# A change to a kernel

A Trainium2 kernel in Tile for eight cores. Each change is traced through the code before it is run; then its result is given, and at the end why.

## The inputs

From the reference program:

~~~python
D_MODEL = 1024
BATCH = 1
SEQ = 512
DEPTH = 1
MEM_LEN = 256
MOBA_HEADS = 8
MOBA_HEAD_DIM = 64
MOBA_BLOCK = 256
MOBA_TOPK = 3
FOX_HEADS = 8
FOX_HEAD_DIM = 64
MEM_HEADS = 4
MEM_HEAD_DIM = 128
Q_BLOCK = 128
ROPE_THETA = 500000.0
ROPE_FRACTION_DIV = 4
N_BRANCHES = 3
D_FF = ((-((-8 * D_MODEL) // 3)) + 255) // 256 * 256
NORM_EPS = 1e-6
MOBA_WIDTH = MOBA_HEADS * MOBA_HEAD_DIM
FOX_WIDTH = FOX_HEADS * FOX_HEAD_DIM
MEM_WIDTH = MEM_HEADS * MEM_HEAD_DIM
IN_SIZES = (MOBA_WIDTH,) * 3 + (FOX_WIDTH,) * 3 + (FOX_HEADS, MEM_WIDTH) + (D_MODEL,) * N_BRANCHES
D_IN = sum(IN_SIZES)
kernel_name = "hybrid_moba_fox_memory_layer"
_drawn_inputs = setup_float32
def setup_float32(seed: int = 0) -> dict:
    key = jax.random.key(0)
    ks = jax.random.split(key, 24)
    L = DEPTH
    def normal(k, shape, scale):
        return jax.random.normal(k, shape, jnp.float32) * scale
    def gain(k, shape):
        return 1.0 + 0.1 * jax.random.normal(k, shape, jnp.float32)
    return {
        "x": normal(ks[0], (BATCH, SEQ, D_MODEL), 1.0),
        "mem": normal(ks[1], (BATCH, MEM_LEN, D_MODEL), 1.0),
        "g_mix": gain(ks[2], (L, D_MODEL)),
        "w_in": normal(ks[3], (L, D_MODEL, D_IN), D_MODEL ** -0.5),
        "b_forget": 4.0 + 0.5 * jax.random.normal(ks[4], (L, FOX_HEADS), jnp.float32),
        "g_q_moba": gain(ks[5], (L, MOBA_HEAD_DIM)),
        "g_k_moba": gain(ks[6], (L, MOBA_HEAD_DIM)),
        "g_q_fox": gain(ks[7], (L, FOX_HEAD_DIM)),
        "g_k_fox": gain(ks[8], (L, FOX_HEAD_DIM)),
        "g_q_mem": gain(ks[9], (L, MEM_HEAD_DIM)),
        "g_k_mem": gain(ks[10], (L, MEM_HEAD_DIM)),
        "g_mem": gain(ks[11], (L, D_MODEL)),
        "w_mem_kv": normal(ks[12], (L, D_MODEL, 2 * MEM_WIDTH), D_MODEL ** -0.5),
        "w_br_moba": normal(ks[13], (L, MOBA_WIDTH, D_MODEL), MOBA_WIDTH ** -0.5),
        "w_br_fox": normal(ks[14], (L, FOX_WIDTH, D_MODEL), FOX_WIDTH ** -0.5),
        "w_br_mem": normal(ks[15], (L, MEM_WIDTH, D_MODEL), MEM_WIDTH ** -0.5),
        "w_out": normal(ks[16], (L, D_MODEL, D_MODEL), D_MODEL ** -0.5),
        "g_ffn": gain(ks[17], (L, D_MODEL)),
        "w_gate": normal(ks[18], (L, D_MODEL, D_FF), D_MODEL ** -0.5),
        "w_up": normal(ks[19], (L, D_MODEL, D_FF), D_MODEL ** -0.5),
        "w_down": normal(ks[20], (L, D_FF, D_MODEL), D_FF ** -0.5),
    }
def setup_float32(seed=0):
    import zlib
    import numpy as np
    out = dict(_drawn_inputs(seed))
    spreads = {}
    factors = {'g_q_moba': 5.983,
     'g_k_moba': 5.891,
     'g_q_fox': 4.584,
     'g_k_fox': 4.977,
     'g_q_mem': 8.0,
     'g_k_mem': 8.0,
     'g_mem': 6.234}
    for name, (base, spread) in spreads.items():
        noise = np.random.default_rng([zlib.crc32(name.encode()), seed]).standard_normal(out[name].shape)
        drawn = base * np.exp(spread * noise) if base else spread * noise
        out[name] = jnp.asarray(drawn.astype(out[name].dtype))
    for name, factor in factors.items():
        out[name] = (out[name] * factor).astype(out[name].dtype)
    return out
def setup_inputs():
    return {k: jnp.asarray(v).astype(jnp.bfloat16) for k, v in setup_float32(0).items()}
~~~

## The kernel

This version passes the check below.

~~~python
from contextlib import ExitStack
import ml_dtypes
import numpy as np
from concourse import mybir, bass
bf = mybir.dt.bfloat16
f32 = mybir.dt.float32
AF = mybir.ActivationFunctionType
OP = mybir.AluOpType
AX = mybir.AxisListType
G = [list(range(8))]
ALL = ("core_a", "core_b", "hbm")
EPS = 1e-6
def input_shard_spec():
    return {
        "w_br_moba": (None, None, ALL),
        "w_br_fox": (None, None, ALL),
        "w_br_mem": (None, None, ALL),
        "w_out": (None, None, ALL),
        "w_gate": (None, None, ALL),
        "w_up": (None, None, ALL),
        "w_down": (None, ALL, None),
    }
def kernel(tc, ins, outs):
    _body(tc, ins, outs)
def _body(tc, ins, outs):
    nc = tc.nc
    V, S, P, T = nc.vector, nc.scalar, nc.gpsimd, nc.tensor
    x, mem, w = ins["x"], ins["mem"], ins["w_in"]
    out = outs[0]
    S.preload_act_table_set("natural_log_exp_and_others")
    def after(a, *bs):
        for b in bs:
            tc.add_manual_dep(a.ins, b.ins.name, mybir.DependencyInfo(mybir.DependencyClass.NoSync, mybir.DependencyReason.DATA),
                              reason="engine order")
    ii = np.arange(128)
    cb = np.zeros((128, 5, 128), np.float32)
    cb[:, 0] = np.eye(128)
    cb[:, 1] = (ii[:, None] <= ii[None, :]) * -1.0
    cb[:, 2] = -1.0
    cb[:, 3] = (ii[None, :] > ii[:, None]) * -1e30
    cb[:, 4] = 2 * np.eye(128)
    inv = 1.0 / (500000.0 ** (np.arange(8) * 2.0 / 16))
    ang = (np.arange(512)[:, None] * inv[None, :])
    cf = np.zeros((128, 2, 4, 16), np.float32)
    for t in range(4):
        a = ang[t * 128:(t + 1) * 128]
        cf[:, 0, t] = np.concatenate([np.cos(a), np.cos(a)], 1)
        cf[:, 1, t] = np.concatenate([np.sin(a), -np.sin(a)], 1)
    cbd = nc.inline_tensor(cb.reshape(128, 640).astype(ml_dtypes.bfloat16))
    cfd = nc.inline_tensor(cf.reshape(128, 128))
    es = ExitStack()
    sb = es.enter_context(tc.sbuf_pool(name="sb", bufs=1))
    wk = es.enter_context(tc.sbuf_pool(name="wk", bufs=2))
    w1 = es.enter_context(tc.sbuf_pool(name="w1", bufs=1))
    banks = [es.enter_context(tc.psum_pool(name=f"bank{i}", bufs=1)) for i in range(8)]
    def bank(i, shape, dt=f32):
        return banks[i].tile(shape, dt, name=f"b{i}", tag="b")
    yall = [sb.tile([128, 8, 256], bf, name=f"yall{c}") for c in range(2)]
    ycall = sb.tile([128, 8, 256], bf, name="ycall")
    mall = [sb.tile([128, 8, 128], bf, name=f"ma{c}") for c in range(4)]
    x2all = [sb.tile([128, 8, 128], bf, name=f"xa{c}") for c in range(4)]
    drs = [sb.tile([128, 8, 128], bf, name=f"dr{rt}") for rt in range(4)]
    fas = [sb.tile([128, 8, 128], bf, name=f"fa{rt}") for rt in range(4)]
    every = [*yall, ycall, *mall, *x2all, *drs, *fas]
    cc = es.enter_context(tc.collective(replica_groups=G, shared_outs=[e[:] for e in every], sems=len(every)))
    left = list(cc.sems)
    def bcast(dst, src, pat, kind="repeat"):
        r = left.pop(0)
        inc = cc.remote_dma_broadcast_einops(dst, src, remote_sem=r, **{kind: pat})
        cc.wait_inc(r, inc, acquire=[dst])
    idt = sb.tile([128, 128], bf, name="idt")
    S.dma_start(out=idt[:], in_=cbd[:, 0:128])
    cbt = sb.tile([128, 4, 128], bf, name="cbt")
    idb, tri, triones, msk, id2 = idt[:], cbt[:, 0, :], cbt[:, 0:2, :], cbt[:, 2, :], cbt[:, 3, :]
    m1 = cbt[:, 1, :]
    xs = [sb.tile([128, 1024], bf, name=f"xs{t}") for t in range(4)]
    ms = [sb.tile([128, 1024], bf, name=f"ms{t}") for t in range(2)]
    wq = sb.tile([128, 8, 386], bf, name="wq")
    V.memset(wq[:, :, 385:386], 0.0)
    wmk = sb.tile([128, 8, 128], bf, name="wmk")
    wmv = sb.tile([128, 8, 128], bf, name="wmv")
    wc = sb.tile([128, 8, 128], bf, name="wc")
    def cols(src, o, n):
        return src[0, :, bass.ds(o, n)].rearrange("(k p) c -> p k c", p=128)
    def load_x(t):
        nc.sync.dma_start(out=xs[t][:], in_=x[0, 128 * t:128 * t + 128, :])
    def load_m(t):
        nc.sync.dma_start(out=ms[t][:], in_=mem[0, 128 * t:128 * t + 128, :])
    load_x(0)
    load_x(1)
    pid = nc.sync.partition_id()
    pidv = nc.vector.partition_id()
    h2 = pid // 2
    for b in range(2):
        for j in range(3):
            nc.sync.dma_start(out=wq[:, :, (1 - b) * 192 + j * 64:(1 - b) * 192 + j * 64 + 64],
                              in_=cols(w, pid * 64 + (b * 3 + j) * 512, 64))
        if b == 0:
            nc.sync.dma_start(out=wq[:, :, 384:385], in_=cols(w, pid + 3072, 1))
    load_x(2)
    load_x(3)
    bfo = sb.tile([128, 1], bf, name="bfo")
    nc.sync.dma_start(out=bfo[:], in_=ins["b_forget"][0:1, bass.ds(pid, 1)].to_broadcast([128, 1]))
    cft = sb.tile([128, 2, 4, 16], f32, name="cft")
    nc.sync.dma_start(out=cft[:].rearrange("p a b c -> p (a b c)"), in_=cfd[:, :])
    grope = sb.tile([128, 2, 16], bf, name="grope")
    nc.sync.dma_start(out=grope[:, 0, :], in_=ins["g_q_moba"][0:1, 0:16].to_broadcast([128, 16]))
    nc.sync.dma_start(out=grope[:, 1, :], in_=ins["g_k_moba"][0:1, 0:16].to_broadcast([128, 16]))
    gmemb = sb.tile([128, 2, 128], bf, name="gmemb")
    nc.sync.dma_start(out=gmemb[:, 0, :], in_=ins["g_q_mem"][0:1, :].to_broadcast([128, 128]))
    nc.sync.dma_start(out=gmemb[:, 1, :], in_=ins["g_k_mem"][0:1, :].to_broadcast([128, 128]))
    nc.sync.dma_start(out=wmk[:], in_=cols(ins["w_mem_kv"], h2 * 128, 128))
    nc.sync.dma_start(out=cbt[:].rearrange("p a b -> p (a b)"), in_=cbd[:, 128:640])
    load_m(0)
    load_m(1)
    nc.sync.dma_start(out=wc[:], in_=cols(w, h2 * 128 + 3080, 128))
    nc.sync.dma_start(out=wmv[:], in_=cols(ins["w_mem_kv"], h2 * 128 + 512, 128))
    grA = sb.tile([16, 128], bf, name="grA")
    S.dma_start(out=grA[0:8, :], in_=ins["g_mix"][0].rearrange("(k p) -> k p", p=128))
    S.dma_start(out=grA[8:16, :], in_=ins["g_mem"][0].rearrange("(k p) -> k p", p=128))
    grB = sb.tile([10, 128], bf, name="grB")
    P.dma_start(out=grB[0:1, 64:128], in_=ins["g_q_moba"][0:1, :])
    P.dma_start(out=grB[0:1, 0:64], in_=ins["g_q_fox"][0:1, :])
    P.dma_start(out=grB[1:2, 64:128], in_=ins["g_k_moba"][0:1, :])
    P.dma_start(out=grB[1:2, 0:64], in_=ins["g_k_fox"][0:1, :])
    P.dma_start(out=grB[2:10, :], in_=ins["g_ffn"][0].rearrange("(k p) -> k p", p=128))
    wg = sb.tile([128, 8, 384], bf, name="wg")
    for b in range(3):
        nc.sync.dma_start(out=wg[:, :, b * 128:b * 128 + 128],
                          in_=w[0, :, bass.ds(pid * 128 + 3592 + 1024 * b, 128)].rearrange("(k p) c -> p k c", p=128))
    wbr = sb.tile([128, 8, 128], bf, name="wbr")
    nc.sync.dma_start(out=wbr[64:128], in_=ins["w_br_moba"][0].rearrange("(r d) c -> d r c", d=64))
    nc.sync.dma_start(out=wbr[0:64], in_=ins["w_br_fox"][0].rearrange("(r d) c -> d r c", d=64))
    wbc = sb.tile([128, 4, 128], bf, name="wbc")
    nc.sync.dma_start(out=wbc[:], in_=ins["w_br_mem"][0].rearrange("(r d) c -> d r c", d=128))
    xo = sb.tile([128, 4, 128], bf, name="xo")
    nc.sync.dma_start(out=xo[:], in_=x[0, :, bass.ds(pid * 128, 128)].rearrange("(t p) c -> p t c", p=128))
    wo = sb.tile([128, 8, 128], bf, name="wo")
    nc.sync.dma_start(out=wo[:], in_=ins["w_out"][0].rearrange("(r d) c -> d r c", d=128))
    wgu = sb.tile([128, 2, 8, 352], bf, name="wgu")
    nc.sync.dma_start(out=wgu[:, 0], in_=ins["w_gate"][0].rearrange("(k p) c -> p k c", p=128))
    nc.sync.dma_start(out=wgu[:, 1], in_=ins["w_up"][0].rearrange("(k p) c -> p k c", p=128))
    wdn = sb.tile([128, 3, 1024], bf, name="wdn")
    nc.sync.dma_start(out=wdn[:, 0:2, :], in_=ins["w_down"][0, 0:256, :].rearrange("(k p) c -> p k c", p=128))
    nc.sync.dma_start(out=wdn[0:96, 2, :], in_=ins["w_down"][0, 256:352, :])
    with tc.manual_schedule():
        wz = sb.tile([128, 512], bf, name="wz")
        V.memset(wz[:], 0.0)
        ones = sb.tile([128, 1], bf, name="ones")
        V.memset(ones[:], 1.0)
        sel = sb.tile([33, 128], bf, name="sel")
        V.memset(sel[:], 0.0)
        V.memset(sel[0:1, :], 1.0)
        V.memset(sel[32:33, :], 1.0)
        cka = sb.tile([33, 512], bf, name="cka")
        V.memset(cka[:], 0.0)
        halfp = sb.tile([128, 1], f32, name="halfp")
        V.memset(halfp[:], -0.5)
        epst = sb.tile([128, 1], f32, name="epst")
        V.memset(epst[:], EPS)
        one1 = sb.tile([128, 1], f32, name="one1")
        V.memset(one1[:], 1.0)
        def warm(n):
            d = bank(7, [128, 512])
            for _ in range(n):
                T.matmul(d[:], lhsT=wz[:, 0:128], rhs=wz[:], start=True, stop=True)
        warm(9)
        gT = sb.tile([128, 26], f32, name="gT")
        gps = bank(6, [128, 16], bf)
        T.transpose(gps[:], grA[:], idb[0:16, 0:16])
        V.tensor_copy(gT[:, 0:16], gps[:])
        gqk = sb.tile([128, 128], f32, name="gqk")
        ropeC = sb.tile([128, 4, 2, 16], f32, name="ropeC")
        ropeS = sb.tile([128, 4, 2, 16], f32, name="ropeS")
        gqc = sb.tile([128, 1], f32, name="gqc")
        gkc = sb.tile([128, 1], f32, name="gkc")
        stat = sb.tile([128, 8, 3], f32, name="stat")
        xT = sb.tile([128, 4, 8, 128], bf, name="xT")
        mT = sb.tile([128, 2, 8, 128], bf, name="mT")
        def stats(i, src):
            sq = w1.tile([128, 1024], bf, name="sqj")
            S.activation(sq[:], src, AF.Square, accum_out=stat[:, i, 0:1])
        def rstat(i, n):
            V.tensor_scalar(stat[:, i:i + n, 2], stat[:, i:i + n, 0], EPS / 1024, EPS * EPS, OP.mult, OP.add)
            S.activation(stat[:, i:i + n, 1], stat[:, i:i + n, 0], AF.Ln, bias=epst[:], scale=1.0 / 1024)
            S.activation(stat[:, i:i + n, 1], stat[:, i:i + n, 1], AF.Exp, scale=-0.5)
        tps = {}
        def transp(key, src, b):
            tps[key] = tp = bank(b, [128, 8, 128], bf)
            for k in range(8):
                T.transpose(tp[:, k, :], src[:, k * 128:k * 128 + 128], idb)
        qT = [sb.tile([128, 2, 128], bf, name=f"qT{t}") for t in range(2)]
        kT = sb.tile([128, 4, 128], bf, name="kT")
        vv = [sb.tile([128, 2, 64], bf, name=f"vv{t}") for t in range(4)]
        lfh = sb.tile([128, 4], bf, name="lfh")
        lfl = sb.tile([128, 4], bf, name="lfl")
        ymf = [sb.tile([128, 256], bf, name=f"ymf{c}") for c in range(2)]
        def heads(pj):
            return pj[:, 0:384].rearrange("p (b c) -> p b c", b=2)
        class Pair:
            def __init__(self, p):
                self.p = p
                self.pj = [None, None]
            def proj(self, i, ks=range(8)):
                if self.pj[i] is None:
                    self.pj[i] = bank(2 * self.p + i, [128, 512])
                for k in ks:
                    T.matmul(self.pj[i][:, 0:385], lhsT=xT[:, 2 * self.p + i, k, :], rhs=wq[:, k, 0:385],
                             start=(k == 0), stop=(k == 7))
            def norm_sq(self):
                self.sq = w1.tile([128, 2, 4, 64], f32, name="sqq")
                for i in range(2):
                    S.activation(self.sq[:, i].rearrange("p (b s) d -> p b (s d)", b=2), heads(self.pj[i])[:, :, 0:128], AF.Square)
            def norm_ss(self):
                p, pj = self.p, self.pj
                ps = slice(2 * p, 2 * p + 2)
                ss = wk.tile([128, 2, 4], f32, name="ss")
                V.tensor_reduce(ss[:].rearrange("p t a -> p (t a)"), self.sq[:].rearrange("p t a d -> p (t a) d"), axis=AX.X, op=OP.add)
                V.scalar_tensor_tensor(ss[:], ss[:], 1.0 / 64, stat[:, ps, 2].unsqueeze(2).to_broadcast([128, 2, 4]), OP.mult, OP.add)
                self.sc = wk.tile([128, 2, 4], f32, name="sc")
                S.activation(self.sc[:], ss[:], AF.Ln)
                S.activation(self.sc[:], self.sc[:], AF.Exp, scale=-0.5)
            def forget(self):
                p, pj = self.p, self.pj
                ps = slice(2 * p, 2 * p + 2)
                self.z = wk.tile([128, 2], f32, name="z")
                self.fa = wk.tile([128, 2], f32, name="fa")
                for i in range(2):
                    V.scalar_tensor_tensor(self.z[:, i:i + 1], pj[i][:, 384:385], stat[:, 2 * p + i, 1:2], bfo[:], OP.mult, OP.add)
                V.scalar_tensor_tensor(self.fa[:], self.z[:], -1.0, self.z[:], OP.mult, OP.min)
                S.activation(self.fa[:], self.fa[:], AF.Exp)
                S.activation(self.fa[:], self.fa[:], AF.Ln, bias=one1[:])
            def scale(self):
                p, pj, sc = self.p, self.pj, self.sc
                self.qk = qk = wk.tile([128, 2, 2, 2, 64], bf, name="qk")
                for i in range(2):
                    V.tensor_tensor(qk[:, i].rearrange("p s b d -> p b s d"),
                                    heads(pj[i])[:, :, 0:128].rearrange("p b (s d) -> p b s d", s=2),
                                    sc[:, i].rearrange("p (b s) -> p b s", b=2).unsqueeze(3).to_broadcast([128, 2, 2, 64]), OP.mult)
                ra = w1.tile([128, 2, 2, 2, 16], f32, name="ra")
                xr = qk[:, :, :, 1, 0:16]
                V.tensor_tensor(ra[:, 0], xr, ropeC[:, 2 * p:2 * p + 2], OP.mult)
                V.tensor_tensor(ra[:, 1], xr, ropeS[:, 2 * p:2 * p + 2], OP.mult)
                V.tensor_tensor(qk[:, :, :, 1, 0:8], ra[:, 0, :, :, 0:8], ra[:, 1, :, :, 8:16], OP.add)
                V.tensor_tensor(qk[:, :, :, 1, 8:16], ra[:, 0, :, :, 8:16], ra[:, 1, :, :, 0:8], OP.add)
            def lf(self):
                p, fa, z = self.p, self.fa, self.z
                V.scalar_tensor_tensor(fa[:], z[:], 0.0, fa[:], OP.min, OP.subtract)
                V.tensor_copy(lfh[:, 2 * p:2 * p + 2], fa[:])
                V.tensor_tensor(lfl[:, 2 * p:2 * p + 2], fa[:], lfh[:, 2 * p:2 * p + 2], OP.subtract)
            def vals(self):
                for i in range(2):
                    S.activation(vv[2 * self.p + i][:], heads(self.pj[i])[:, :, 128:192], AF.Copy, scale=stat[:, 2 * self.p + i, 1:2])
            def turn(self, bk, bq):
                p, qk = self.p, self.qk
                tk, tq = bank(bk, [128, 2, 128], bf), bank(bq, [128, 2, 128], bf)
                for s, d in ((1, tk), (0, tq)):
                    for i in range(2):
                        T.transpose(d[:, i, :], qk[:, i, s].rearrange("p b d -> p (b d)"), idb)
                V.tensor_scalar(kT[:, 2 * p:2 * p + 2, :], tk[:], gkc[:], None, OP.mult)
                S.activation(qT[p][:], tq[:], AF.Copy, scale=gqc[:])
            def cums(self, b):
                p = self.p
                ck = bank(b, [33, 2, 128])
                n = 0
                for t_ in range(2 * p + 2):
                    for l in (lfh, lfl):
                        lhs = l[:, t_:t_ + 1].to_broadcast([128, 33])
                        if t_ < 2 * p:
                            T.matmul(ck[:], lhsT=lhs, rhs=m1.unsqueeze(1).to_broadcast([128, 2, 128]), start=(n == 0), stop=False)
                        elif t_ == 2 * p:
                            T.matmul(ck[:], lhsT=lhs, rhs=triones, start=(n == 0), stop=False)
                        else:
                            T.matmul(ck[:, 1, :], lhsT=lhs, rhs=tri, start=False, stop=(l is lfl))
                        n += 1
                c0 = slice(256 * p, 256 * p + 256)
                ckf = ck[:].rearrange("p a b -> p (a b)")
                tb = wk.tile([33, 256], bf, name="tb")
                S.copy(tb[32:33], ckf[32:33])
                S.copy(cka[0:1, c0], ckf[0:1])
                V.tensor_tensor(cka[32:33, c0], ckf[32:33], tb[32:33], OP.subtract)
        class Attn:
            def __init__(self, t, *bs):
                self.t, self.n, self.bs = t, 128 * (t + 1), bs
                self.nm = w1.tile([128, 2], f32, name=f"nm{t}")
                self.rs = w1.tile([128, 2], f32, name=f"rs{t}")
                self.pr = sb.tile([128, 2, 128 * (t + 1)], bf, name=f"pr{t}")
                self.s = [None, None]
            def scores(self):
                t, n = self.t, self.n
                self.s = [bank(b, [128, n])[:] for b in self.bs]
                for h in (1, 0):
                    T.matmul(self.s[h], lhsT=qT[t // 2][h * 64:h * 64 + 64, t % 2, :],
                             rhs=kT[h * 64:h * 64 + 64, 0:t + 1, :].rearrange("p a b -> p (a b)"), start=True, stop=False)
                for h in (1, 0):
                    T.matmul(self.s[h][:, n - 128:n], lhsT=idb, rhs=msk, start=False, stop=(h == 1))
                T.matmul(self.s[0], lhsT=sel[:], rhs=cka[:, 0:n], start=False, stop=True)
            def top(self):
                for h in (1, 0):
                    V.tensor_reduce(self.nm[:, h:h + 1], self.s[h], axis=AX.X, op=OP.max, negate=True)
            def exp(self, hs=(1, 0)):
                for h in hs:
                    S.activation(self.pr[:, h, :], self.s[h], AF.Exp, bias=self.nm[:, h:h + 1], accum_out=self.rs[:, h:h + 1])
            def diag(self):
                ri = wk.tile([128, 2], f32, name="ri")
                V.reciprocal(ri[:], self.rs[:])
                self.dg = wk.tile([128, 2, 128], bf, name="dg")
                for h in (1, 0):
                    V.tensor_scalar(self.dg[:, h, :], idb, ri[:, h:h + 1], None, OP.mult)
            def turn(self, b0, b1):
                t = self.t
                self.pts = [wk.tile([128, 4, 128], bf, name=f"pts{h}") for h in range(2)]
                for h, b in ((1, b1), (0, b0)):
                    pt = bank(b, [128, t + 1, 128])
                    for j in range(t + 1):
                        T.matmul(pt[:, j, :], lhsT=self.pr[:, h, j * 128:j * 128 + 128], rhs=self.dg[:, h, :], start=True, stop=True)
                    if h == 0:
                        S.copy(self.pts[h][:, 0:t + 1, :], pt[:])
                    else:
                        V.tensor_copy(self.pts[h][:, 0:t + 1, :], pt[:])
            def pv(self, b):
                t = self.t
                y = bank(b, [128, 128])
                for h in (1, 0):
                    for j in range(t + 1):
                        T.matmul(y[h * 64:h * 64 + 64, :], lhsT=vv[j][:, h, :], rhs=self.pts[h][:, j, :], start=(j == 0), stop=(j == t))
                V.tensor_copy(ymf[t // 2][:, (t % 2) * 128:(t % 2) * 128 + 128], y[:])
        wkl = sb.tile([128, 8, 128], bf, name="wkl")
        wcl = sb.tile([128, 8, 128], bf, name="wcl")
        wkh = sb.tile([128, 8, 128], bf, name="wkh")
        wch = sb.tile([128, 8, 128], bf, name="wch")
        xhT = sb.tile([128, 2, 8, 128], bf, name="xhT")
        ftmp = [sb.tile([128, 8, 128], f32, name=f"ftmp{i}") for i in range(2)]
        def fold1(src, go, tmp):
            P.tensor_tensor(tmp[:], src[:], gT[:, go:go + 8].unsqueeze(2).to_broadcast([128, 8, 128]), OP.mult)
        def fold2(tmp, hi, lo):
            P.tensor_tensor(lo[:], tmp[:], hi[:], OP.subtract)
        def foldhi(src, go, hi, ks, act=False):
            for k in ks:
                if act:
                    S.activation(hi[:, k, :], src[:, k, :], AF.Copy, scale=gT[:, go + k:go + k + 1])
                else:
                    V.tensor_scalar(hi[:, k, :], src[:, k, :], gT[:, go + k:go + k + 1], None, OP.mult)
        hv = pidv % 2
        mv = sb.tile([128, 2, 128], bf, name="mv")
        yc = sb.tile([128, 256], bf, name="yc")
        class Mem:
            def __init__(self):
                self.pj, self.hi, self.lo, self.ss, self.sc, self.th, self.tl = [[None, None] for _ in range(7)]
                for g in range(2):
                    self.hi[g], self.lo[g], self.th[g], self.tl[g] = [sb.tile([128, 2, 128], bf, name=f"hl{n}{g}") for n in "abcd"]
            def proj(self, g, b):
                self.pj[g] = pj = bank(b, [128, 2, 128])
                src, hi, lo = ((mT, wkh, wkl), (xhT, wch, wcl))[g]
                for i in range(2):
                    for k in range(8):
                        T.matmul(pj[:, i, :], lhsT=src[:, i, k, :], rhs=hi[:, k, :], start=(k == 0), stop=False)
                        T.matmul(pj[:, i, :], lhsT=src[:, i, k, :], rhs=lo[:, k, :], start=False, stop=(k == 7))
            def projv(self, b):
                pv = bank(b, [128, 2, 128])
                for i in range(2):
                    for k in range(8):
                        T.matmul(pv[:, i, :], lhsT=mT[:, i, k, :], rhs=wmv[:, k, :], start=(k == 0), stop=(k == 7))
                for i in range(2):
                    S.activation(mv[:, i], pv[:, i], AF.Copy, scale=stat[:, 4 + i, 1:2])
            def norm_sq(self, g):
                self.sq = w1.tile([128, 2, 128], f32, name=f"sqm{g}")
                S.activation(self.sq[:], self.pj[g][:], AF.Square)
            def norm_ss(self, g):
                ss = wk.tile([128, 2], f32, name=f"ssm{g}")
                V.tensor_reduce(ss[:], self.sq[:], axis=AX.X, op=OP.add)
                V.scalar_tensor_tensor(ss[:], ss[:], 1.0 / 128, stat[:, 4 + 2 * g:6 + 2 * g, 2], OP.mult, OP.add)
                self.sc[g] = sc = wk.tile([128, 2], f32, name=f"scm{g}")
                S.activation(sc[:], ss[:], AF.Ln)
                S.activation(sc[:], sc[:], AF.Exp, scale=-0.5)
            def split(self, g):
                pj = self.pj[g]
                if g == 0:
                    kf = w1.tile([128, 2, 128], f32, name="kf")
                    for i in range(2):
                        V.scalar_tensor_tensor(kf[:, i], pj[:, i], self.sc[0][:, i:i + 1], gqk[:], OP.mult, OP.mult)
                    pj = kf
                S.copy(self.hi[g][:], pj[:])
                V.tensor_tensor(self.lo[g][:], pj[:], self.hi[g][:], OP.subtract)
            def turn(self, g, bh, bl):
                th_, tl_ = bank(bh, [128, 2, 128], bf), bank(bl, [128, 2, 128], bf)
                for d, s_ in ((th_, self.hi[g]), (tl_, self.lo[g])):
                    for i in range(2):
                        T.transpose(d[:, i, :], s_[:, i, :], idb)
                S.copy(self.th[g][:], th_[:])
                V.tensor_copy(self.tl[g][:], tl_[:])
            def scores(self, b):
                self.s = s = bank(b, [128, 2, 256])
                (kh, qh), (kl, ql) = self.th, self.tl
                for t in range(2):
                    for n, (q, k) in enumerate(((qh, kh), (qh, kl), (ql, kh))):
                        T.matmul(s[:, t, :], lhsT=q[:, t, :], rhs=k[:].rearrange("p a b -> p (a b)"), start=(n == 0), stop=(n == 2))
            def top(self):
                mx = w1.tile([128, 2], f32, name="mxm")
                V.tensor_reduce(mx[:], self.s[:], axis=AX.X, op=OP.max)
                self.nm = w1.tile([128, 2], f32, name="nmm")
                V.scalar_tensor_tensor(self.nm[:], mx[:], -1.0, self.sc[1][:], OP.mult, OP.mult)
            def exp(self):
                self.pr = w1.tile([128, 2, 256], bf, name="prm")
                self.rs = rs = w1.tile([128, 2], f32, name="rsm")
                for t in range(2):
                    S.activation(self.pr[:, t], self.s[:, t, :], AF.Exp, bias=self.nm[:, t:t + 1], scale=self.sc[1][:, t:t + 1],
                                 accum_out=rs[:, t:t + 1])
            def diag(self):
                ri = wk.tile([128, 2], f32, name="ri")
                V.reciprocal(ri[:], self.rs[:])
                self.dg = w1.tile([128, 2, 128], bf, name="dgm")
                for t in range(2):
                    V.tensor_scalar(self.dg[:, t, :], idb, ri[:, t:t + 1], None, OP.mult)
            def out(self, bt, by):
                pt = bank(bt, [128, 2, 256])
                for t in range(2):
                    for j in range(2):
                        T.matmul(pt[:, j, t * 128:t * 128 + 128], lhsT=self.pr[:, t, j * 128:j * 128 + 128], rhs=self.dg[:, t, :],
                                 start=True, stop=True)
                pts = w1.tile([128, 2, 256], bf, name="ptsm")
                V.tensor_copy(pts[:], pt[:])
                y = bank(by, [128, 256])
                for j in range(2):
                    T.matmul(y[:], lhsT=mv[:, j], rhs=pts[:, j, :], start=(j == 0), stop=(j == 1))
                V.tensor_copy(yc[:], y[:])
        rb = sb.tile([128, 4], bf, name="rb")
        rbc = sb.tile([128, 512], f32, name="rbc")
        th = sb.tile([128, 3, 512], bf, name="th")
        gas = {}
        def rows_r(b):
            V.tensor_copy(rb[:], stat[:, 0:4, 1])
            rbp = bank(b, [128, 512])
            for t in range(4):
                T.matmul(rbp[:, t * 128:t * 128 + 128], lhsT=rb[:, t:t + 1].to_broadcast([128, 128]), rhs=idb, start=True, stop=True)
            V.tensor_copy(rbc[:], rbp[:])
        def fold_wg(b):
            P.tensor_tensor(wg[:, :, b * 128:b * 128 + 128], wg[:, :, b * 128:b * 128 + 128],
                            gT[:, 0:8].unsqueeze(2).to_broadcast([128, 8, 128]), OP.mult)
        def gate(b, bk):
            ga = bank(bk, [128, 512])
            for k in range(8):
                T.matmul(ga[:], lhsT=wg[:, k, b * 128:b * 128 + 128], rhs=xT[:, :, k, :], start=(k == 0), stop=(k == 7))
            gas[b] = gs = w1.tile([128, 512], bf, name=f"gs{b}")
            V.tensor_tensor(gs[:], ga[:], rbc[:], OP.mult)
        def gate_act(b):
            S.activation(th[:, b, :], gas[b][:], AF.Tanh, scale=0.5)
        mms = {}
        def branch(c, b0, b1):
            z = [bank(b0, [128, 256]), bank(b1, [128, 256])]
            for r in range(8):
                for h in range(2):
                    T.matmul(z[h][:], lhsT=wbr[h * 64:h * 64 + 64, r, :], rhs=yall[c][h * 64:h * 64 + 64, r, :],
                             start=(r == 0), stop=(r == 7))
            cs = slice(256 * c, 256 * c + 256)
            mm = [wk.tile([128, 256], bf, name=f"mm{b}") for b in range(3)]
            V.scalar_tensor_tensor(mm[0][:], th[:, 0, cs], 1.0, z[1][:], OP.add, OP.mult)
            V.scalar_tensor_tensor(mm[1][:], th[:, 1, cs], 1.0, z[0][:], OP.add, OP.mult)
            V.tensor_tensor(mm[2][:], mm[0][:], mm[1][:], OP.add)
            mms[c] = mm[2]
        FF = ((0, 128), (128, 128), (256, 96))
        rsl = [slice(rt * 128, rt * 128 + 128) for rt in range(4)]
        st = [dict() for _ in range(4)]
        r2 = [sb.tile([128, 1], f32, name=f"r2{rt}") for rt in range(4)]
        x2o = [sb.tile([128, 128], bf, name=f"x2o{c}") for c in range(4)]
        def merge(rt, b):
            zc = bank(b, [128, 128])
            c, t = rt // 2, rt % 2
            for r in range(4):
                T.matmul(zc[:], lhsT=wbc[:, r, :], rhs=ycall[:, 2 * r + c, t * 128:t * 128 + 128], start=(r == 0), stop=(r == 3))
            m2 = wk.tile([128, 128], bf, name="m2")
            V.scalar_tensor_tensor(m2[:], th[:, 2, rsl[rt]], 1.0, zc[:], OP.add, OP.mult)
            mg = sb.tile([128, 128], bf, name=f"mg{rt}")
            V.tensor_tensor(mg[:], m2[:], mms[c][:, t * 128:t * 128 + 128], OP.add)
            bcast(mall[rt][:], mg[:], "R p f -> S p R f")
        def proj_out(rt, b):
            xp = bank(b, [128, 128])
            T.matmul(xp[:], lhsT=xo[:, rt, :], rhs=id2, start=True, stop=False)
            for r in range(8):
                T.matmul(xp[:], lhsT=wo[:, r, :], rhs=mall[rt][:, r, :], start=False, stop=(r == 7))
            S.activation(x2o[rt][:], xp[:], AF.Copy, scale=0.5)
            bcast(x2all[rt][:], x2o[rt][:], "R p f -> S p R f")
        def sq2(rt):
            st[rt]["sq"] = sq = wk.tile([128, 8, 128], bf, name="sq2")
            V.tensor_tensor(sq[:], x2all[rt][:], x2all[rt][:], OP.mult)
        def sums(rt, b):
            sq = st[rt]["sq"]
            ssp = bank(b, [128, 1])
            for k in range(8):
                T.matmul(ssp[:], lhsT=sq[:, k, :], rhs=ones[:], start=(k == 0), stop=(k == 7))
            rr = r2[rt][:]
            V.tensor_scalar(rr, ssp[:], 1.0 / 1024, EPS, OP.mult, OP.add)
            P.tensor_tensor(rr, rr, halfp[:], OP.pow)
        def up(rt, i, b):
            st[rt][i] = gu = bank(b, [128, 352])
            for k in range(8):
                T.matmul(gu[:], lhsT=x2all[rt][:, k, :], rhs=wgu[:, i, k, :], start=(k == 0), stop=(k == 7))
        def silu(rt):
            st[rt]["sg"] = sg = wk.tile([128, 352], bf, name="sg")
            S.activation(sg[:], st[rt][0][:], AF.Silu, scale=r2[rt][:])
        def mul(rt):
            st[rt]["act"] = act = wk.tile([128, 352], bf, name="act")
            V.scalar_tensor_tensor(act[:], st[rt][1][:], r2[rt][:], st[rt]["sg"][:], OP.mult, OP.mult)
        def turn(rt, b):
            act = st[rt]["act"]
            ta = bank(b, [128, 3, 128], bf)
            for i, (o, n) in enumerate(FF):
                T.transpose(ta[0:n, i, :], act[:, o:o + n], idb)
            st[rt]["aT"] = aT = wk.tile([128, 3, 128], bf, name="aT")
            S.copy(aT[:, 0:2, :], ta[:, 0:2, :])
            S.copy(aT[0:96, 2, :], ta[0:96, 2, :])
        def down(rt, b0, b1):
            aT = st[rt]["aT"]
            db = wk.tile([128, 8, 128], bf, name="db")
            for hh, b in ((0, b0), (1, b1)):
                dn = bank(b, [128, 512])
                for i, (o, n) in enumerate(FF):
                    T.matmul(dn[:], lhsT=aT[0:n, i, :], rhs=wdn[0:n, i, hh * 512:hh * 512 + 512], start=(i == 0), stop=(i == 2))
                half = db[:, 4 * hh:4 * hh + 4, :].rearrange("p a b -> p (a b)")
                if hh == 0:
                    S.copy(half, dn[:])
                else:
                    V.tensor_copy(half, dn[:])
            bcast(drs[rt][:], db[:], "R p S f -> S p R f", "rearrange")
        def fin(rt, b):
            fo = bank(b, [128, 128])
            T.matmul(fo[:], lhsT=x2o[rt][:], rhs=idb, start=True, stop=False)
            for r in range(8):
                T.matmul(fo[:], lhsT=idb, rhs=drs[rt][:, r, :], start=False, stop=(r == 7))
            fs = wk.tile([128, 128], bf, name="fs")
            V.tensor_copy(fs[:], fo[:])
            bcast(fas[rt][:], fs[:], "R p f -> S p R f")
            nc.sync.dma_start(out=out[0, rt * 128:rt * 128 + 128, :], in_=fas[rt][:].rearrange("p a b -> p (a b)"))
        transp("x0", xs[0], 4)
        V.tensor_copy(xT[:, 0], tps["x0"][:])
        stats(0, xs[0][:])
        transp("x1", xs[1], 5)
        V.tensor_copy(xT[:, 1], tps["x1"][:])
        stats(1, xs[1][:])
        rstat(0, 2)
        warm(14)
        gps2 = bank(6, [128, 10], bf)
        T.transpose(gps2[:], grB[:], idb[0:10, 0:10])
        V.tensor_copy(gT[:, 16:26], gps2[:])
        V.tensor_scalar(gqc[:], gT[:, 16:17], 0.125, None, OP.mult)
        V.memset(gqc[64:80, :], 0.125)
        V.tensor_copy(gkc[:], gT[:, 17:18])
        V.memset(gkc[64:80, :], 1.0)
        for k in range(8):
            V.tensor_scalar(wq[:, k, :], wq[:, k, :], gT[:, k:k + 1], None, OP.mult)
        pa, pb = Pair(0), Pair(1)
        pa.proj(0)
        stats(2, xs[2][:])
        transp("x2", xs[2], 4)
        V.tensor_copy(xT[:, 2], tps["x2"][:])
        stats(3, xs[3][:])
        pa.proj(1)
        transp("x3", xs[3], 5)
        for i in range(2):
            for tab, k in ((ropeC, 0), (ropeS, 1)):
                P.tensor_tensor(tab[:, :, i, :], cft[:, k, :, :], grope[:, i, :].unsqueeze(1).to_broadcast([128, 4, 16]), OP.mult)
        P.tensor_tensor(gqk[:], gmemb[:, 0, :], gmemb[:, 1, :], OP.mult)
        P.tensor_scalar(gqk[:], gqk[:], 128 ** -0.5, None, OP.mult)
        foldhi(wmk, 8, wkh, range(8))
        fold1(wmk, 8, ftmp[0])
        fold2(ftmp[0], wkh, wkl)
        pa.norm_sq()
        S.copy(xT[:, 3], tps["x3"][:])
        rstat(2, 2)
        pb.proj(0)
        pa.norm_ss()
        pa.forget()
        stats(4, ms[0][:])
        pb.proj(1)
        pa.scale()
        pa.lf()
        pa.vals()
        stats(5, ms[1][:])
        pa.turn(4, 5)
        pb.norm_sq()
        transp("m0", ms[0], 6)
        transp("m1", ms[1], 7)
        pb.norm_ss()
        pb.forget()
        S.copy(mT[:, 0], tps["m0"][:])
        pa.cums(0)
        pb.scale()
        V.tensor_copy(mT[:, 1], tps["m1"][:])
        fold1(wc, 0, ftmp[1])
        foldhi(wc, 0, wch, range(8))
        fold2(ftmp[1], wch, wcl)
        m = Mem()
        m.proj(0, 1)
        V.tensor_copy(xhT[:], xT[:, bass.ds(hv * 2, 2)])
        rstat(4, 2)
        V.tensor_copy(stat[:, 6:8, :], stat[:, bass.ds(hv * 2, 2), :])
        pb.lf()
        pb.vals()
        pb.turn(4, 5)
        pb.cums(2)
        m.norm_sq(0)
        m.norm_ss(0)
        m.proj(1, 3)
        m.split(0)
        a0, a1, a2, a3 = Attn(0, 0, 1), Attn(1, 6, 7), Attn(2, 2, 4), Attn(3, 5, 7)
        a2.scores()
        a2.top()
        m.turn(0, 0, 1)
        S.copy(m.hi[1][:], m.pj[1][:])
        V.tensor_tensor(m.lo[1][:], m.pj[1][:], m.hi[1][:], OP.subtract)
        a3.scores()
        m.norm_sq(1)
        a2.exp()
        m.turn(1, 0, 1)
        m.norm_ss(1)
        a3.top()
        m.scores(6)
        m.top()
        a3.exp()
        m.exp()
        m.diag()
        fold1(wmv, 8, wmv)
        m.projv(3)
        m.out(2, 4)
        bcast(ycall[:], yc[:], "R p f -> S p R f")
        a0.scores()
        a0.top()
        a0.exp()
        a1.scores()
        a1.top()
        a1.exp()
        S.preload_act_table_set("silu_and_others")
        a0.diag()
        a0.turn(2, 3)
        a1.diag()
        a0.pv(4)
        a1.turn(0, 1)
        a1.pv(5)
        bcast(yall[0][:], ymf[0][:], "R p f -> S p R f")
        for b in range(3):
            fold_wg(b)
        a2.diag()
        a2.turn(6, 5)
        rows_r(1)
        a3.diag()
        a2.pv(7)
        a3.turn(0, 2)
        gate(0, 3)
        a3.pv(6)
        bcast(yall[1][:], ymf[1][:], "R p f -> S p R f")
        gate_act(0)
        gate(1, 4)
        gate_act(1)
        gate(2, 5)
        gate_act(2)
        for k in range(8):
            P.tensor_scalar(wgu[:, 0, k, :], wgu[:, 0, k, :], gT[:, 18 + k:19 + k], None, OP.mult)
        for k in range(8):
            V.tensor_scalar(wgu[:, 1, k, :], wgu[:, 1, k, :], gT[:, 18 + k:19 + k], None, OP.mult)
        branch(0, 0, 1)
        merge(0, 2)
        merge(1, 3)
        branch(1, 4, 5)
        merge(2, 6)
        merge(3, 7)
        proj_out(0, 0)
        proj_out(1, 1)
        proj_out(2, 2)
        proj_out(3, 3)
        sq2(0)
        up(0, 0, 4)
        sums(0, 6)
        up(0, 1, 5)
        silu(0)
        mul(0)
        sq2(1)
        up(1, 0, 0)
        sums(1, 7)
        up(1, 1, 1)
        silu(1)
        mul(1)
        turn(0, 2)
        sq2(2)
        up(2, 0, 4)
        sums(2, 6)
        up(2, 1, 5)
        silu(2)
        mul(2)
        turn(1, 3)
        down(0, 0, 1)
        sq2(3)
        up(3, 0, 2)
        sums(3, 7)
        up(3, 1, 3)
        silu(3)
        mul(3)
        down(1, 4, 5)
        turn(2, 6)
        fin(0, 7)
        down(2, 0, 1)
        turn(3, 2)
        fin(1, 3)
        down(3, 4, 5)
        fin(2, 6)
        fin(3, 7)
    es.close()
~~~

## The check

Each version is built for the chip and then run in the instruction-level simulator with its race detector on. The run must end, and the outputs must be finite and agree with the reference within bounds. A version can fail by a data race, a semaphore race, a deadlock, NaN or inf, wrong values, a read of memory that it has not written, or a refusal by the build. The simulator fills memory that was never written with NaN and refuses most reads of bytes that still belong to an earlier tile. Tile gives a tile its slot at its first write; tiles of one tag take their slots in the order in which the code first writes them, while other ready work may be reordered; a deadlock over slots is found when the kernel is built. The race detector takes semaphore waits and drains, with what follows from them, as order. Queue order serves between TensorE's matmuls and transposes, except in the row-tile case below; on another engine it does not order a compute instruction's write after an earlier compute instruction's read, whatever the distance. It also counts as data races, when nothing orders them, two engines on one PSUM bank and 32-partition quadrant, reads included; two matmuls from different row tiles of one tiling mode into one bank and quadrant; and two Pool instructions in which different Q7 cores both read or both write the same 16 partitions, the cores being counted from each operand's start partition. A wait on an engine's compute instruction covers its earlier compute instructions. Most reads of SBUF or PSUM bytes last written under another tensor's name are refused, padding included.

## Change 1, to the kernel above

~~~diff
--- before.py
+++ after.py
@@ -97,23 +97,23 @@
                               in_=cols(w, pid * 64 + (b * 3 + j) * 512, 64))
         if b == 0:
             nc.sync.dma_start(out=wq[:, :, 384:385], in_=cols(w, pid + 3072, 1))
-    load_x(2)
-    load_x(3)
     bfo = sb.tile([128, 1], bf, name="bfo")
     nc.sync.dma_start(out=bfo[:], in_=ins["b_forget"][0:1, bass.ds(pid, 1)].to_broadcast([128, 1]))
+    load_x(2)
     cft = sb.tile([128, 2, 4, 16], f32, name="cft")
     nc.sync.dma_start(out=cft[:].rearrange("p a b c -> p (a b c)"), in_=cfd[:, :])
     grope = sb.tile([128, 2, 16], bf, name="grope")
     nc.sync.dma_start(out=grope[:, 0, :], in_=ins["g_q_moba"][0:1, 0:16].to_broadcast([128, 16]))
     nc.sync.dma_start(out=grope[:, 1, :], in_=ins["g_k_moba"][0:1, 0:16].to_broadcast([128, 16]))
+    load_x(3)
     gmemb = sb.tile([128, 2, 128], bf, name="gmemb")
     nc.sync.dma_start(out=gmemb[:, 0, :], in_=ins["g_q_mem"][0:1, :].to_broadcast([128, 128]))
     nc.sync.dma_start(out=gmemb[:, 1, :], in_=ins["g_k_mem"][0:1, :].to_broadcast([128, 128]))
     nc.sync.dma_start(out=wmk[:], in_=cols(ins["w_mem_kv"], h2 * 128, 128))
     nc.sync.dma_start(out=cbt[:].rearrange("p a b -> p (a b)"), in_=cbd[:, 128:640])
+    nc.sync.dma_start(out=wc[:], in_=cols(w, h2 * 128 + 3080, 128))
     load_m(0)
     load_m(1)
-    nc.sync.dma_start(out=wc[:], in_=cols(w, h2 * 128 + 3080, 128))
     nc.sync.dma_start(out=wmv[:], in_=cols(ins["w_mem_kv"], h2 * 128 + 512, 128))
     grA = sb.tile([16, 128], bf, name="grA")
     S.dma_start(out=grA[0:8, :], in_=ins["g_mix"][0].rearrange("(k p) -> k p", p=128))
@@ -538,10 +538,10 @@
         V.tensor_copy(xT[:, 1], tps["x1"][:])
         stats(1, xs[1][:])
         rstat(0, 2)
-        warm(14)
         gps2 = bank(6, [128, 10], bf)
         T.transpose(gps2[:], grB[:], idb[0:10, 0:10])
         V.tensor_copy(gT[:, 16:26], gps2[:])
+        warm(14)
         V.tensor_scalar(gqc[:], gT[:, 16:17], 0.125, None, OP.mult)
         V.memset(gqc[64:80, :], 0.125)
         V.tensor_copy(gkc[:], gT[:, 17:18])
@@ -564,105 +564,108 @@
         foldhi(wmk, 8, wkh, range(8))
         fold1(wmk, 8, ftmp[0])
         fold2(ftmp[0], wkh, wkl)
+        fold1(wc, 0, ftmp[1])
+        fold2(ftmp[1], wch, wcl)
+        fold1(wmv, 8, wmv)
         pa.norm_sq()
         S.copy(xT[:, 3], tps["x3"][:])
-        rstat(2, 2)
         pb.proj(0)
         pa.norm_ss()
         pa.forget()
-        stats(4, ms[0][:])
+        rstat(2, 2)
+        foldhi(wc, 0, wch, range(4), True)
+        pa.vals()
         pb.proj(1)
         pa.scale()
         pa.lf()
-        pa.vals()
-        stats(5, ms[1][:])
+        foldhi(wc, 0, wch, range(4, 8))
         pa.turn(4, 5)
-        pb.norm_sq()
         transp("m0", ms[0], 6)
         transp("m1", ms[1], 7)
+        pb.norm_sq()
+        S.copy(mT[:, 0], tps["m0"][:])
         pb.norm_ss()
+        V.tensor_copy(mT[:, 1], tps["m1"][:])
         pb.forget()
-        S.copy(mT[:, 0], tps["m0"][:])
         pa.cums(0)
+        a0, a1, a2, a3 = Attn(0, 4, 5), Attn(1, 0, 6), Attn(2, 2, 4), Attn(3, 5, 7)
+        m = Mem()
         pb.scale()
-        V.tensor_copy(mT[:, 1], tps["m1"][:])
-        fold1(wc, 0, ftmp[1])
-        foldhi(wc, 0, wch, range(8))
-        fold2(ftmp[1], wch, wcl)
-        m = Mem()
         m.proj(0, 1)
-        V.tensor_copy(xhT[:], xT[:, bass.ds(hv * 2, 2)])
-        rstat(4, 2)
-        V.tensor_copy(stat[:, 6:8, :], stat[:, bass.ds(hv * 2, 2), :])
-        pb.lf()
         pb.vals()
-        pb.turn(4, 5)
-        pb.cums(2)
-        m.norm_sq(0)
-        m.norm_ss(0)
-        m.proj(1, 3)
-        m.split(0)
-        a0, a1, a2, a3 = Attn(0, 0, 1), Attn(1, 6, 7), Attn(2, 2, 4), Attn(3, 5, 7)
-        a2.scores()
-        a2.top()
-        m.turn(0, 0, 1)
-        S.copy(m.hi[1][:], m.pj[1][:])
-        V.tensor_tensor(m.lo[1][:], m.pj[1][:], m.hi[1][:], OP.subtract)
-        a3.scores()
-        m.norm_sq(1)
-        a2.exp()
-        m.turn(1, 0, 1)
-        m.norm_ss(1)
-        a3.top()
-        m.scores(6)
-        m.top()
-        a3.exp()
-        m.exp()
-        m.diag()
-        fold1(wmv, 8, wmv)
-        m.projv(3)
-        m.out(2, 4)
-        bcast(ycall[:], yc[:], "R p f -> S p R f")
         a0.scores()
         a0.top()
         a0.exp()
+        V.tensor_copy(xhT[:], xT[:, bass.ds(hv * 2, 2)])
+        pb.lf()
         a1.scores()
+        pb.turn(7, 2)
         a1.top()
+        stats(4, ms[0][:])
+        stats(5, ms[1][:])
         a1.exp()
+        m.norm_sq(0)
+        pb.cums(3)
+        m.proj(1, 4)
+        a0.diag()
+        rstat(4, 2)
+        V.tensor_copy(stat[:, 6:8, :], stat[:, bass.ds(hv * 2, 2), :])
+        m.norm_ss(0)
+        a1.diag()
+        m.split(0)
+        S.copy(m.hi[1][:], m.pj[1][:])
+        V.tensor_tensor(m.lo[1][:], m.pj[1][:], m.hi[1][:], OP.subtract)
+        m.norm_sq(1)
+        a0.turn(0, 5)
+        a2.bs = (2, 7)
+        a2.scores()
+        m.turn(0, 1, 6)
+        a2.top()
+        m.turn(1, 3, 4)
+        m.norm_ss(1)
+        a2.exp()
+        a0.pv(0)
+        m.scores(5)
+        m.top()
+        a3.bs = (1, 6)
+        a3.scores()
+        m.exp()
+        a1.turn(3, 4)
+        m.projv(0)
+        m.diag()
+        a3.top()
+        a3.exp()
         S.preload_act_table_set("silu_and_others")
-        a0.diag()
-        a0.turn(2, 3)
-        a1.diag()
-        a0.pv(4)
-        a1.turn(0, 1)
-        a1.pv(5)
+        a1.pv(2)
         bcast(yall[0][:], ymf[0][:], "R p f -> S p R f")
         for b in range(3):
             fold_wg(b)
+        m.out(5, 7)
+        bcast(ycall[:], yc[:], "R p f -> S p R f")
         a2.diag()
-        a2.turn(6, 5)
-        rows_r(1)
+        a2.turn(3, 4)
+        rows_r(0)
         a3.diag()
-        a2.pv(7)
-        a3.turn(0, 2)
-        gate(0, 3)
-        a3.pv(6)
+        a2.pv(2)
+        a3.turn(1, 6)
+        gate(0, 5)
+        a3.pv(7)
         bcast(yall[1][:], ymf[1][:], "R p f -> S p R f")
         gate_act(0)
-        gate(1, 4)
+        gate(1, 0)
         gate_act(1)
-        gate(2, 5)
+        gate(2, 3)
         gate_act(2)
+        branch(0, 1, 2)
+        merge(0, 4)
+        merge(1, 6)
         for k in range(8):
             P.tensor_scalar(wgu[:, 0, k, :], wgu[:, 0, k, :], gT[:, 18 + k:19 + k], None, OP.mult)
+        branch(1, 5, 7)
+        merge(2, 0)
+        merge(3, 3)
         for k in range(8):
             V.tensor_scalar(wgu[:, 1, k, :], wgu[:, 1, k, :], gT[:, 18 + k:19 + k], None, OP.mult)
-        branch(0, 0, 1)
-        merge(0, 2)
-        merge(1, 3)
-        branch(1, 4, 5)
-        merge(2, 6)
-        merge(3, 7)
         proj_out(0, 0)
         proj_out(1, 1)
         proj_out(2, 2)
~~~

### Trace

1. The hunks, in the order of the diff:
   - Loads: `load_x(2)`, `load_x(3)` and the `wc` load change place on the sync queue. They touch `xs[2]`, `xs[3]`, `bfo`, `cft`, `grope`, `wc` and `ms`.
   - `warm(14)` moves behind the `gps2` transpose and its copy. It touches banks 7 and 6.
   - Pool: `fold1(wc, 0, ftmp[1])`, `fold2(ftmp[1], wch, wcl)` and `fold1(wmv, 8, wmv)` move up, behind the `wmk` folds.
   - `foldhi(wc, 0, wch, ...)` is split: k 0..3 on ScalarE, k 4..7 on VectorE, both at new places.
   - `rstat(2, 2)`, `pa.vals`, `pb.norm_sq`, `stats(4)` and `stats(5)` move.
   - Attention and memory phase: reordered with new banks, `a0` (4,5), `a1` (0,6), `a2.bs = (2, 7)`, `a3.bs = (1, 6)`.
   - Tail: gates take banks 5, 0, 3; branches take 1, 2 and 5, 7; merges take 4, 6, 0, 3. The two `wgu` scalings move among them.

2. Loads. Every moved load writes its own tile in the `sb` pool (bufs=1, distinct names). The consumers come much later: `stats(2, xs[2][:])`, `transp("x3", ...)`, and `fold1(wc, ...)` in the scheduled part. Tile derives the waits from the tile accesses, so only arrival times change. Closed.

3. `warm(14)`. It allocates bank 7, writes it and nobody reads it. Its next user is `transp("m1", ms[1], 7)`, also on TensorE. `gps2` sits in bank 6 and is read by `V.tensor_copy(gT[:, 16:26], gps2[:])` before `transp("m0", ms[0], 6)`. Closed.

4. The Pool folds. For `wmk` the order in the code is:
   - `foldhi(wmk, 8, wkh, range(8))` writes `wkh[:, 0..7, :]`.
   - `fold1(wmk, 8, ftmp[0])` writes `ftmp[0]`.
   - `fold2(ftmp[0], wkh, wkl)` computes `ftmp[0] - wkh`.

   Writer before reader, so this one is sound.

   For `wc` the new order is:
   - `fold1(wc, 0, ftmp[1])` writes `ftmp[1]`; its inputs are `wc` (DMA) and `gT[:, 0:8]` (copied from `gps`). Sound.
   - `fold2(ftmp[1], wch, wcl)` expands to `P.tensor_tensor(lo[:], tmp[:], hi[:], OP.subtract)` with hi = `wch`.

   Who has written `wch` by then? The tile is made by `wch = sb.tile([128, 8, 128], bf, name="wch")`, which writes nothing. The only writers in the kernel are the two calls `foldhi(wc, 0, wch, range(4), True)` and `foldhi(wc, 0, wch, range(4, 8))`.

   The first follows `rstat(2, 2)`, after `pa.forget()`. The second follows `pa.lf()`. Both come after `fold2` in the code. No memset or DMA touches `wch`.

5. Could the dependency tracking still make `fold2` wait for the later `foldhi`? Tile records read-after-write, write-after-read and write-after-write edges as instructions are traced, from the access history of the tile. When `fold2` is traced, `wch` has no earlier write, so there is no read-after-write edge to draw. The later `foldhi` writes give the opposite edge: they must wait for the Pool read. So the read is placed before the writes, on every schedule.

   No manual dependency is added either, since `after` is defined but never called. `fold2` therefore reads all 8 × 128 bf16 elements per partition of `wch`, 2048 bytes, before any is written. A slot is given to a tile at its first write, so the read also comes before `wch` has a slot. A read of never-written memory is certain here.

   Consequence downstream: `wcl` feeds `T.matmul(pj[:, i, :], lhsT=src[:, i, k, :], rhs=lo[:, k, :], ...)` in `m.proj(1, 4)`, so the bytes do matter. NaN fill would reach the memory queries and `ycall`. The bad read itself comes first.

6. `fold1(wmv, 8, wmv)`, in place on Pool: it needs the `wmv` DMA and `gT[:, 8:16]`, both earlier. Its reader `m.projv(0)` comes later. Closed.

7. The split `foldhi` itself. On ScalarE, `AF.Copy` with a per-partition `scale=gT[:, go + k:go + k + 1]` reads and writes SBUF, which that engine may do. k 0..3 and k 4..7 are disjoint, and `m.proj(1, 4)` reads both afterwards. Legal in itself; only its place behind `fold2` is wrong.

8. Bank reuse in the attention phase, each bank's previous reader against its next first write:
   - Bank 0: `pa.pj[0]` (last `pa.vals`/`pa.scale`), then `pa.cums(0)`, then `a1` head 0 (read by `a1.exp`), `a0.turn(0, 5)`, `a0.pv(0)`, `m.projv(0)`, `rows_r(0)`, `gate(1, 0)`. Each is read before the next one allocates.
   - Bank 1: `pa.pj[1]`, `m.proj(0, 1)` (read by `m.norm_sq(0)` and `m.split(0)`), `m.turn(0, 1, 6)`, `a3.scores`, `a3.turn(1, 6)`. In order.
   - Bank 2: `pb.pj[0]` (last `pb.vals`), `pb.turn(7, 2)`, `a2.scores` (read by `a2.exp`), `a1.pv(2)`, `a2.pv(2)`. In order.
   - Bank 3: `pb.pj[1]`, `pb.cums(3)`, `m.turn(1, 3, 4)`, `a1.turn(3, 4)`, `a2.turn(3, 4)`, `gate(2, 3)`. In order.
   - Bank 4: `pa.turn`, `a0` head 0 (read by `a0.exp`), `m.proj(1, 4)` (read by the copy to `m.hi[1]`, the subtract and `m.norm_sq(1)`), `m.turn(1, 3, 4)`, `a1.turn`, `a2.turn`. In order.
   - Bank 5: `pa.turn`, `a0` head 1, `a0.turn`, `m.scores(5)` (read by `m.exp`), `m.out(5, 7)`, `gate(0, 5)`. In order.
   - Bank 6: `m0`, `a1` head 1, `m.turn(0, 1, 6)`, `a3` head 1, `a3.turn`. In order.
   - Bank 7: `m1`, `pb.turn(7, 2)`, `a2` head 1, `m.out(5, 7)`, `a3.pv(7)`. In order.

   No slot cycle shows.

9. Rotating tags. `dg` has two slots: `a2.diag()` follows `a0.turn(0, 5)`, and `a3.diag()` follows `a1.turn(3, 4)`. `pts0` and `pts1` have two slots each: `a2.turn` follows `a0.pv(0)`, and `a3.turn` follows `a1.pv(2)`. Closed.

10. Data readiness elsewhere. `a1.scores()` reads `cka[:, 0:256]`, written by `pa.cums(0)`. `a2.scores()` follows `pb.turn` and `pb.cums(3)`. `m.norm_ss(0)` reads `stat[:, 4:6, 2]` after `rstat(4, 2)`, and `m.norm_ss(1)` reads `stat[:, 6:8, 2]` after the copy. `pb.norm_ss()` reads `stat[:, 2:4, 2]` after `rstat(2, 2)`. These hold.

11. Tail. Banks 1 and 2 for `branch(0, 1, 2)` are free after `a3.turn` and `a2.pv(2)`; bank 4 after `a2.turn`, and bank 6 after `a3.turn`. `proj_out(0, 0)` follows `merge(2, 0)`, whose read of bank 0 comes first. The `wgu` scalings still precede `up(0, 0, 4)`. Closed.

12. Weighing. One fault was found, and it holds on every schedule: `fold2(ftmp[1], wch, wcl)` reads `wch` before either `foldhi(wc, ...)` has written it, and the tracked order keeps it that way. NaN in the output would only follow from that read. The forecast is a read of memory never written.

Verdict before the run: it reads memory that it has not written, or goes out of bounds (chance of passing: 2 in 100).

### Result

The version read memory that it had not written, or went out of bounds.

~~~text
concourse.bass_interp.WorkerFailure: Worker process crashed during simulation: 1 (exit code 1), 2 (exit code 1), 3 (exit code 1), 4 (exit code 1), 5 (exit code 1), 6 (exit code 1), 7 (exit code 1), 8 (exit code 1)
Worker 1 raised RuntimeError: Attempt to read data for sbuf tensor wch_279 (id: 80) accessed memory that's uninitialized
(The other workers' errors are in this exception's `raised`, and on stderr.)
~~~

## Trying a fix

Steps 4 and 5 already found this fault: worker 1's uninitialized `wch_279` is the `wch` operand of `fold2(ftmp[1], wch, wcl)`. The repair moves only that subtraction behind the second `foldhi(wc, ...)`, leaving both Pool multiplies and the split fold where the change put them.

~~~diff
--- before.py
+++ after.py
@@ -566,5 +566,4 @@
         fold2(ftmp[0], wkh, wkl)
         fold1(wc, 0, ftmp[1])
-        fold2(ftmp[1], wch, wcl)
         fold1(wmv, 8, wmv)
         pa.norm_sq()
@@ -580,4 +579,5 @@
         pa.lf()
         foldhi(wc, 0, wch, range(4, 8))
+        fold2(ftmp[1], wch, wcl)
         pa.turn(4, 5)
         transp("m0", ms[0], 6)
~~~

All eight slices of `wch` are written, four on ScalarE and four on VectorE, before the Pool read is traced, so `fold2` waits for both writers; `m.proj(1, 4)` still comes after `wcl`. No tile or byte is added, and no later write of `ftmp[1]` exists. The remaining risk is a second fault in the reordered banks, hidden by the early stop, though a recount of their readers finds none. Chance of passing: 88 in 100.

The patched version passed the check.

The run confirms that the moved line suffices in the simulator; the patched version was not run on a chip. The patch cures the fault: `fold2(ftmp[1], wch, wcl)` now waits for both parts of `wch`. It gives up only that line's early place on Pool. The matching `fold2(ftmp[0], wkh, wkl)` already followed its `foldhi`, so no other place needs mending.

## Why change 1 failed

Tile records dependencies in the order in which the code issues instructions, so a read issued before its writers has nothing to wait for. Before the change the order `fold1`, `foldhi(wc, 0, wch, range(8))`, `fold2` protected these lines. A chip would be harmed too: `wcl` would be the scaled weight minus whatever SBUF held, and `m.proj(1, 4)` multiplies by it. Not run.

The trace in hindsight. The forecast was right, and steps 4 and 5 decided it.

The failing version was built, so its slots held no deadlock, but its simulation stopped too early to settle the rest of steps 8 to 11. The patched version keeps that order and passed.

To carry over. When a change moves a read or a write (here the read of `wch` in `fold2`), list for each operand the writes whose values the read needs, and check that they are issued before it in the code, because Tile draws the dependency from that order.
